# A change to a kernel

A Trainium2 kernel in raw Bass. Each change is traced through the code before it is run; then its result is given, and at the end why.

## The inputs

From the reference program:

~~~python
D_MODEL = 1024
BATCH = 1
SEQ = 128
DEPTH = 2
DEC_BATCH = 1
DEC_SEQ = 1024
PAST_LEN = 128
GRID_W = 64
HEAD_DIM = 64
H_ATTN = 6
KV_ATTN = 2
H_MLSTM = 4
H_NBHD = 6
D_FF = 4 * D_MODEL
Q_BLOCK = 128
MLSTM_CHUNK = 64
NA_ROWS = 8
NA_COLS = 16
ROPE_THETA = 10000.0
EPS = 1e-6
N_MOD = 6
W_ATTN = H_ATTN * HEAD_DIM
W_KV = KV_ATTN * HEAD_DIM
W_MLSTM = H_MLSTM * HEAD_DIM
W_NBHD = H_NBHD * HEAD_DIM
MIX_WIDTH = W_ATTN + W_MLSTM + W_NBHD
N_GATES = 4 * H_MLSTM
IN_SPLITS = (W_ATTN, W_KV, W_KV, W_MLSTM, W_MLSTM, W_MLSTM, W_MLSTM, N_GATES, W_NBHD, W_NBHD, W_NBHD)
IN_WIDTH = sum(IN_SPLITS)
kernel_name = "hybrid_diffusion_gqa_mlstm_natten_step"
~~~

The reference program's inputs, by name, type and shape:

~~~text
x_prompt: float32 [1, 128, 1024]
x_sample: float32 [1, 1024, 1024]
c: float32 [1, 1024]
cache_k_attn: float32 [1, 2, 128, 2, 64]
cache_v_attn: float32 [1, 2, 128, 2, 64]
cache_k_nbhd: float32 [1, 2, 128, 6, 64]
cache_v_nbhd: float32 [1, 2, 128, 6, 64]
state_mlstm_C: float32 [1, 2, 2, 4, 64, 64]
state_mlstm_n: float32 [1, 2, 2, 4, 64]
state_mlstm_m: float32 [1, 2, 2, 4]
c_ctx: float32 [1024]
w_ada: float32 [2, 1024, 6144]
b_ada: float32 [2, 6144]
g_pre_mix: float32 [2, 1024]
g_post_mix: float32 [2, 1024]
g_pre_ffn: float32 [2, 1024]
g_post_ffn: float32 [2, 1024]
w_in: float32 [2, 1024, 2832]
q_norm_attn: float32 [2, 64]
k_norm_attn: float32 [2, 64]
mlstm_gate_bias: float32 [2, 16]
mlstm_out_norm: float32 [2, 4, 64]
nbhd_rel_bias: float32 [2, 6, 15, 31]
w_out: float32 [2, 1024, 1024]
w_ffn_up: float32 [2, 1024, 4096]
w_ffn_down: float32 [2, 4096, 1024]
~~~

## The kernel

This version passes the check below. Parts that the changes do not touch are left out, as marked.

~~~python
from contextlib import ExitStack
import concourse.bass as bass
import concourse.mybir as mybir
import numpy as np
ALU = mybir.AluOpType
ACT = mybir.ActivationFunctionType
AX = mybir.AxisListType
F32 = mybir.dt.float32
F32R = mybir.dt.float32r
P = 128
D = 1024
KD = D // P
DEPTH = 2
LAT = 8
NT = LAT + 1
PROMPT = LAT
TOK = NT * P
CTX_SLOT = 8
PROMPT_SLOT = 9
NSLOT = 10
HD = 64
# ... lines 22 to 33 left out
VA = HD + 1
# ... lines 35 to 37 left out
BIAS_U = 18
BIAS_DR = 20
BIAS_W = 2 * GRID_W - 1
# ... lines 41 to 46 left out
def shape_constants():
    f = np.float32
    ident = np.eye(P, dtype=f)
# ... lines 50 to 62 left out
    causal = np.zeros((P, 2, P), f)
    causal[:, 0] = np.where(s[:, None] <= s[None, :], 0, NEG)
    causal[:, 1] = np.where(s[:, None] >= s[None, :], 0, NEG)
    window = np.full((P, WIN_TYPES, WIN_ROWS, GRID_W), NEG, f)
    for t in (0, 1, 2, 6, 7):
        for p in range(P):
            r, c = 2 * t + p // GRID_W, p % GRID_W
# ... lines 70 to 90 stand in the diff
        self.eng, self.sem, self.n = eng, sem, 0
    def __call__(self, ins):
        self.n += 1
        ins.then_inc(self.sem, 1)
        self.eng.wait_ge(self.sem, self.n)
def build(nc, I, O):
    sems = {}
    with ExitStack() as ctx:
        sem_stack = ExitStack()
        dve_step = act_step = pool_step = None
        def sem(name):
            if name not in sems:
                sems[name] = sem_stack.enter_context(nc.semaphore(name))
            return sems[name]
        def open_section():
# ... lines 106 to 108 left out
            pool_step = Steps(nc.gpsimd, sem("pool_steps"))
# ... lines 110 to 118 left out
        def sb(name, shape, stack=ctx, dtype=F32):
            return stack.enter_context(nc.sbuf_tensor(name, shape, dtype))
        def dram(name, shape):
            return nc.dram_tensor(name, shape, F32, kind="Internal").ap()
        ps = ctx.enter_context(nc.psum_tensor("ps", [P, 8, 512], F32))
        psf = ps[:, :, :].rearrange("p b n -> p (b n)")
        x_dram = dram("x_residual", (TOK, D))
        bias_pitch = BIAS_DR * BIAS_W
        bias_dram = dram("bias_by_column", (DEPTH, 6, GRID_W * bias_pitch))
# ... lines 128 to 139 stand in the diff
        modT = sb("modT", [P, 4, KD, 2])
        gate = sb("gate", [P, 2, 2, D])
        mix = sb("mix", [P, NT, D])
        small = sb("small", [P, 256])
# ... lines 144 to 151 stand in the diff
                sp.dma_start(x_dram[LAT * P:TOK, :], I["x_prompt"]).then_inc(sem("residual_copied"), 16)
                for l in range(DEPTH):
# ... lines 154 to 165 stand in the diff
            def _(act):
                act.dma_start(condT[:, :, :], I["condT"]).then_inc(sem("cond_loaded"), 16)
                act.wait_ge(sem("cond_loaded"), 16)
                act.activation(cond_e[:, :, :], condT[:, :, :], ACT.Exp, scale=-1.0).then_inc(sem("cond_exp"), 1)
# ... lines 170 to 177 left out
        with nc.Fori(0, DEPTH) as l:
            def modulation():
                NC_ = 6 * D // 512
                RING = 3
                with ExitStack() as own:
# ... lines 183 to 187 left out
                    with nc.Block() as block:
                        @block.sync
                        def _(sp):
                            sp.dma_start(row[:, :], I["b_ada"][bass.ds(l, 1), :].to_broadcast([2, 6 * D])).then_inc(sem("mod_rows_loaded"), 16)
                            for s in range(2):
                                sp.dma_start(gpost[:, s, :], I["g_post"][bass.ds(l, 1), s, :].to_broadcast([2, D])).then_inc(sem("mod_rows_loaded"), 16)
# ... lines 194 to 247 left out
            def residual_norm(tag, sub, norm):
                with ExitStack() as own:
                    xt = sb(f"{tag}_x_tiles", [P, 3, D], own)
                    junk = sb(f"{tag}_norm_junk", [P, D], own)
# ... lines 252 to 266 left out
                    with nc.Block() as block:
# ... lines 268 to 285 left out
                        def _(act):
# ... lines 287 to 296 left out
                            def modulate(t):
# ... lines 298 to 301 left out
                                for k in range(4, KD):
                                    a = act.activation(modulated(t, k), psf[:, t % 2 * 1024 + k * P:t % 2 * 1024 + (k + 1) * P],
                                                       ACT.Identity, bias=modT[:, 2 * norm, k, c:c + 1],
                                                       scale=modT[:, 2 * norm + 1, k, c:c + 1])
# ... lines 306 to 329 left out
                        def _(dve):
# ... lines 331 to 353 left out
                            def low_part(t):
                                dve.wait_ge(hi_done, t + 1)
                                tt = slice(t * P, (t + 1) * P)
# ... lines 357 to 379 left out
            def attention(tag, units, own, n_bias_cols):
                nu = len(units)
                P_sb = sb(f"{tag}_probs", [P, 2, NT * P], own)
                PT = sb(f"{tag}_probsT", [P, 2, NT * P], own)
# ... lines 384 to 498 left out
            def mixer_a():
                with ExitStack() as own:
# ... lines 501 to 505 left out
                    with ExitStack() as inner:
# ... lines 507 to 515 left out
                        with nc.Block() as block:
# ... lines 517 to 587 left out
                            def _(dve):
# ... lines 589 to 591 left out
                                def norm_and_rotate(t):
# ... lines 593 to 608 left out
                                    for part in range(2):
                                        src = Z[:, t, :].rearrange("p (h f s d) -> p h f s d", f=2, s=2, d=q16)[:, :, :, 1 - part, :]
                                        dst = r2[:, :].rearrange("p (h f s d) -> p h f s d", f=2, s=2, d=q16)[:, :, :, part, :]
# ... lines 612 to 624 left out
                    for t in [PROMPT] + list(range(LAT)):
                        s = key_slot(t)
                        for h in range(6):
                            n = h // 3
                            rows = slice(n * HD, (n + 1) * HD)
# ... lines 630 to 642 left out
            def mixer_c(pair):
                tag = f"c{pair}"
                with ExitStack() as own:
                    QK = sb(f"{tag}_qkT", [P, 2, NSLOT * P], own)
                    V = sb(f"{tag}_v", [P, NSLOT, P], own)
# ... lines 648 to 652 left out
                    with nc.Block() as block:
                        @block.sync
                        def _(sp):
# ... lines 656 to 662 left out
                            for j in range(2):
                                by_column = bias_dram[l, 2 * pair + j, GRID_W - 1:GRID_W - 1 + GRID_W * (bias_pitch - 1)].rearrange("(c j) -> c j", c=GRID_W)
                                for r in range(2):
                                    rows = by_column[:, (1 - r) * BIAS_W:(1 - r + BIAS_U) * BIAS_W].rearrange("c (u k) -> c u k", k=BIAS_W)
# ... lines 667 to 675 left out
                        def _(pe):
# ... lines 677 to 695 left out
                            pe.transpose(ps[:, 7, 0:P], QK[:, 1, PROMPT_SLOT * P:NSLOT * P], ident[:, :]).then_inc(sem(f"{tag}_k_prompt_turned"), 1)
                        @block.scalar
                        def _(act):
                            for j in range(6):
# ... lines 700 to 702 left out
                                if n < 2:
                                    act.mul(QK[:, m, n * 384:(n + 1) * 384], ps[:, j % 3, 0:384], s).then_inc(sem(f"{tag}_qk_copied"), 1)
                                else:
                                    act_step(act.mul(QK[:, m, 768:1024], ps[:, j % 3, 0:256], s))
                                    act.mul(QK[:, m, PROMPT_SLOT * P:NSLOT * P], ps[:, j % 3, 256:384], s).then_inc(sem(f"{tag}_qk_copied"), 1)
# ... lines 708 to 712 left out
                        def _(dve):
                            for t in range(NT):
                                dve.wait_ge(sem(f"{tag}_v_projected"), t + 1)
                                dve.tensor_copy(V[:, key_slot(t), :], ps[:, 3 + t % 3, 0:P]).then_inc(sem(f"{tag}_v_copied"), 1)
                    units = []
                    for t in [PROMPT] + list(range(LAT)):
                        s = key_slot(t)
                        for j in range(2):
                            rows = slice(j * HD, (j + 1) * HD)
# ... lines 722 to 733 left out
                    with nc.Block() as block:
# ... lines 735 to 738 left out
                        def _(pool):
                            pool_step(pool.memset(biased[:, :, WIN:WIN + P], 0.0))
                            for i, u in enumerate(units):
# ... lines 742 to 746 left out
                                u0 = window_start_row(t) - 2 * t + NA_ROWS
                                pool.tensor_tensor(biased[:, u["bias_n"] % 2, 0:WIN], T[:, j, u0 * GRID_W:u0 * GRID_W + WIN],
                                                   window[:, window_type(t), :], ALU.add).then_inc(bias_ready, 1)
# ... lines 750 to 756 stand in the diff
                    HB = sb("b_h_backward", [P, NT, 256], own)
                    cols = sb("b_columns", [P, 4, 2, NT, 4], own)
                    decay = sb("b_decay", [P, 2, 2, NT], own)
                    state = sb("b_state", [P, 2, 2, 2 * VA], own)
                    state_p = sb("b_state_prompt", [P, 2, 2, 2 * VA], own)
                    gn = sb("b_out_norm", [P, 256], own)
                    cuts = ((OFF_B, 256), (OFF_B + 256, 256), (OFF_B + 512, 256), (OFF_B + 768, 272))
                    gbias = small[:, 96:112]
                    with nc.Block() as block:
                        @block.sync
                        def _(sp):
# ... lines 768 to 771 left out
                            sp.dma_start(gbias, I["gate_bias"][bass.ds(l, 1), :].to_broadcast([P, 16])).then_inc(sem("b_rows_loaded"), 16)
                            sp.dma_start(gn[:, :], I["out_norm"][bass.ds(l, 1), :].to_broadcast([P, 256])).then_inc(sem("b_rows_loaded"), 16)
                            sp.wait_ge(sem("b_state_cleared"), 1)
                            for d in range(2):
                                for h in range(4):
                                    pr, j = h // 2, h % 2
                                    rows = slice(j * HD, (j + 1) * HD)
                                    sp.dma_start(state[rows, d, pr, j * VA:j * VA + HD], I["state_C"][l, d, h]).then_inc(sem("b_state_loaded"), 16)
                                    sp.dma_start(state[rows, d, pr, j * VA + HD:(j + 1) * VA], I["state_n"][l, d, h]).then_inc(sem("b_state_loaded"), 16)
                            sp.wait_ge(sem("b_rows_loaded"), 32)
                            sp.wait_ge(sem("b_state_loaded"), 16 * 16)
                        @block.gpsimd
# ... lines 784 to 791 stand in the diff
                            for j in range(6):
                                m, n = j // 3, j % 3
                                if j >= 4:
                                    pe.wait_ge(sem("b_copied"), j - 3)
                                for k in range(KD):
# ... lines 797 to 803 stand in the diff
                                pe.wait_ge(sem(f"b_w_loaded{c % 2}"), 16 * (c // 2 + 1))
                                n = cuts[c][1]
                                for t in range(NT):
                                    j = 6 + (c - 1) * NT + t
                                    pe.wait_ge(sem("b_copied"), j - 3)
# ... lines 809 to 813 left out
                                pe.sem_inc(sem("b_w_used"), 1)
                            for t in range(NT):
                                if t >= 2:
                                    pe.wait_ge(sem("b_kT_copied"), t - 1)
# ... lines 818 to 821 left out
                        def _(act):
                            for j in range(6 + 3 * NT):
# ... lines 824 to 827 left out
                                else:
                                    c, t = (j - 6) // NT + 1, (j - 6) % NT
                                    if c == 1:
                                        a = act.mul(K[:, t, :], ps[:, j % 4, 0:256], SCALE)
                                    elif c == 2:
                                        a = act.copy(V[:, t, :, 0:HD], ps[:, j % 4, 0:256].rearrange("p (h d) -> p h d", d=HD))
# ... lines 834 to 845 stand in the diff
                    B_, A_, M_, WI, AE, FA, FM = (rows_of(i) for i in range(7))
                    LF = B_
                    small_rows = hflat[0:36, 7 * TOK:7 * TOK + 64]
# ... lines 849 to 854 stand in the diff
                    with ExitStack() as inner:
# ... lines 856 to 861 stand in the diff
                                sp.wait_ge(sem("b_m_cleared"), 1)
                                for d in range(2):
                                    sp.dma_start(m_in[32 * d:32 * d + 4, 0:1], I["state_m"][l, d]).then_inc(sem("b_m0_loaded"), 16)
                                sp.wait_ge(sem("b_m0_loaded"), 32)
                                sp.wait_ge(sem("b_stabiliser_done"), 1)
                                for d in range(2):
                                    sp.dma_start(O["new_m"][l, d], m_out[32 * d:32 * d + 4, PROMPT:NT]).then_inc(sem("b_m_stored"), 16)
# ... lines 869 to 877 stand in the diff
                                act_step(act.activation(e1[:, :, :], e1[:, :, :], ACT.Exp, scale=-1.0))
                                act.activation(e1[:, :, :], e1[:, :, :], ACT.Ln, bias=1.0).then_inc(sem("b_gate_ln"), 1)
                                act.wait_ge(sem("b_arguments"), 1)
                                act_step(act.activation(WI, WI, ACT.Exp))
                                act_step(act.activation(AE, AE, ACT.Exp))
                                act_step(act.activation(B_, B_, ACT.Exp))
                                act_step(act.activation(dec, dec, ACT.Exp))
                                act.sem_inc(sem("b_exponentials"), 1)
                            @block.vector
                            def _(dve):
# ... lines 888 to 892 left out
                                dve.sem_inc(sem("b_gate_abs"), 1)
                                dve.wait_ge(sem("b_gate_ln"), 1)
                                for d in range(2):
                                    dve_step(dve.tensor_copy(gI[:, :, 32 * d:32 * d + 4], r4[:, :, d, 0, :]))
                                    dve_step(dve.scalar_tensor_tensor(gF[:, :, 32 * d:32 * d + 4], r4[:, :, d, 1, :], 0.0, e4[:, :, d, :],
                                                                      ALU.min, ALU.subtract))
                                dve.sem_inc(sem("b_gates_ready"), 1)
                                dve.wait_ge(sem("b_gates_turned"), 1)
                                for b, dst in ((0, A_), (3, LF)):
                                    src = psf[0:36, b * 512:b * 512 + TOK]
                                    dve_step(dve.tensor_copy(dst[0:4, :], src[0:4, :]))
# ... lines 904 to 918 stand in the diff
                                dve_step(dve.tensor_tensor(W3, m_in.unsqueeze(2).to_broadcast([36, NT, P]), M3, ALU.subtract))
                                dve_step(dve.tensor_tensor(E3, A3, mlast.unsqueeze(2).to_broadcast([36, NT, P]), ALU.subtract))
                                dve_step(dve.scalar_tensor_tensor(B_, B_, -1.0, M_, ALU.mult, ALU.subtract))
                                dve_step(dve.tensor_tensor(dec, m_in, mlast, ALU.subtract))
                                dve.sem_inc(sem("b_arguments"), 1)
# ... lines 924 to 935 left out
                                dve.sem_inc(sem("b_rows_ready"), 1)
# ... lines 937 to 941 left out
                                for d in range(2):
                                    src = ps[:, 4 + d, 0:4 * NT].rearrange("p (j c) -> p j c", j=4)
                                    for j in range(2):
                                        rows = slice(j * HD, (j + 1) * HD)
                                        dve.tensor_copy(decay[rows, d, :, :], src[rows, j:4:2, :])
                            @block.tensor
                            def _(pe):
# ... lines 949 to 954 left out
                                for q, src in enumerate((FA, FW[:, :], M_, A_)):
                                    for t in range(NT):
                                        for d in range(2):
                                            o = q % 2 * 64 + t * 4
                                            r = slice(32 * d, 32 * d + 4)
                                            pe.transpose(ps[:, q // 2 * 2 + d, o:o + 4], src[r, t * P:(t + 1) * P], ident[r, r])
                                for d in range(2):
                                    r = slice(32 * d, 32 * d + 4)
                                    mm = pe.matmul(ps[:, 4 + d, 0:4 * NT], ones[r, :], dec_diag[r, :], start=True, stop=True)
# ... lines 964 to 1023 stand in the diff
                        def _(act):
# ... lines 1025 to 1078 stand in the diff
                            for d in range(2):
                                for h in range(4):
                                    pr, j = h // 2, h % 2
                                    rows = slice(j * HD, (j + 1) * HD)
                                    sp.dma_start(O["new_C"][l, d, h], state_p[rows, d, pr, j * VA:j * VA + HD]).then_inc(sem("b_state_stored"), 16)
# ... lines 1084 to 1120 stand in the diff
                w_out = I["w_out"][l].rearrange("(k p) n -> p k n", p=P)
                with ExitStack() as own:
                    raw = sb("w_out_raw", [P, 2, KD, CUT], own)
                    w_hi = sb("w_out_hi", [P, 2, KD, CUT], own, F32R)
                    w_lo = sb("w_out_lo", [P, 2, KD, CUT], own, F32R)
                    with nc.Block() as block:
# ... lines 1127 to 1133 left out
                        def _(pe):
# ... lines 1135 to 1140 left out
                            for c in range(NCUT):
                                pe.wait_ge(sem("o_w_lo"), c + 1)
                                for t in range(NT):
# ... lines 1144 to 1148 left out
                                    tt = slice(t * P, (t + 1) * P)
# ... lines 1150 to 1155 left out
                        def _(dve):
                            def weights(c):
                                dve.wait_ge(sem("o_w_hi"), c + 1)
                                dve.tensor_tensor(w_lo[:, c % 2, :, :], raw[:, c % 2, :, :], w_hi[:, c % 2, :, :].bitcast(F32),
                                                  ALU.subtract).then_inc(sem("o_w_lo"), 1)
                            weights(0)
                            for t in range(NT):
                                tt = slice(t * P, (t + 1) * P)
                                dve.wait_ge(sem("o_mix_hi"), t + 1)
                                dve.tensor_tensor(lo[:, :, tt], psf[:, t % 2 * 1024:t % 2 * 1024 + 1024].rearrange("p (k n) -> p k n", n=P),
                                                  hi[:, :, tt].bitcast(F32), ALU.subtract).then_inc(sem("o_mix_lo"), 1)
# ... lines 1167 to 1360 left out
~~~

## The check

Each version is built for the chip and then run in the instruction-level simulator with its race detector on. The run must end, and the outputs must be finite and agree with the reference within bounds. A version can fail by a data race, a semaphore race, a deadlock, NaN or inf, wrong values, a read of memory that it has not written, or a refusal by the build. The simulator fills memory that was never written with NaN and refuses most reads of bytes that still belong to an earlier tile.

## Change 1, to the kernel above

~~~diff
--- before.py
+++ after.py
@@ -70,21 +70,18 @@
             rs = min(max(r - NA_ROWS // 2, 0), ROWS - NA_ROWS) - window_start_row(t)
             cs = min(max(c - NA_COLS // 2, 0), GRID_W - NA_COLS)
             window[p, window_type(t), rs:rs + NA_ROWS, cs:cs + NA_COLS] = 0
-    neg_select = np.zeros((36, 4, P), f)
+    neg_select = np.zeros((P, 2, 4, P), f)
     diagonal = np.zeros((36, 4, NT), f)
     for j in range(4):
-        for b in (0, 32):
-            neg_select[b + j, j] = -1
-            diagonal[b + j, j] = 1
-    blocks = np.zeros((P, 2, 2, VA), f)
-    blocks[:HD, :, 0] = 1
-    blocks[HD:, :, 1] = 1
+        for d in range(2):
+            neg_select[32 * d + j, d, j] = -1
+            diagonal[32 * d + j, j] = 1
     cond_select = np.zeros((2, 2, P), f)
     cond_select[0, 0] = cond_select[1, 1] = 1
     return {
         "ident": ident, "cos": cos.copy(), "sin": sin.copy(), "causal": causal,
         "window": window.reshape(P, WIN_TYPES * WIN), "neg_select": neg_select,
-        "diagonal": diagonal, "blocks": blocks.reshape(P, 4 * VA), "cond_select": cond_select,
+        "diagonal": diagonal, "cond_select": cond_select,
     }
 class Steps:
     def __init__(self, eng, sem):
@@ -128,12 +125,10 @@
         bias_copied = ctx.enter_context(nc.semaphore("bias_copied"))
         ident = sb("ident_sb", [P, P])
         causal = sb("causal_sb", [P, 2, P])
-        neg_select = sb("neg_select_sb", [36, 4, P])
+        neg_select = sb("neg_select_sb", [P, 2, 4, P])
         diagonal = sb("diagonal_sb", [36, 4, NT])
-        blocks = sb("blocks_sb", [P, 4 * VA])
         cond_select = sb("cond_select_sb", [2, 2, P])
         ones = sb("ones", [36, P])
-        zeros = sb("zeros", [36, P])
         minus_half = sb("minus_half", [P, NT * 4])
         condT = sb("condT", [P, KD, 2])
         cond_e = sb("cond_e", [P, KD, 2])
@@ -144,8 +139,8 @@
         with nc.Block() as block:
             @block.sync
             def _(sp):
-                for k, t in (("ident", ident[:, :]), ("causal", causal[:, :, :]), ("neg_select", neg_select[:, :, :]),
-                             ("diagonal", diagonal[:, :, :]), ("blocks", blocks[:, :]),
+                for k, t in (("ident", ident[:, :]), ("causal", causal[:, :, :]), ("neg_select", neg_select[:, :, :, :]),
+                             ("diagonal", diagonal[:, :, :]),
                              ("cond_select", cond_select[:, :, :])):
                     sp.dma_start(t, I[k]).then_inc(sem("constants_loaded"), 16)
                 sp.dma_start(x_dram[0:LAT * P, :], I["x_sample"]).then_inc(sem("residual_copied"), 16)
@@ -154,12 +149,11 @@
                     for h in range(6):
                         sp.dma_start(bias_dram[l, h].rearrange("(c j) -> c j", c=GRID_W),
                                      I["bias_rows"][l, h:h + 1, :].to_broadcast([GRID_W, bias_pitch])).then_inc(bias_copied, 16)
-                sp.wait_ge(sem("constants_loaded"), 6 * 16)
+                sp.wait_ge(sem("constants_loaded"), 5 * 16)
                 sp.wait_ge(sem("residual_copied"), 2 * 16)
             @block.gpsimd
             def _(pool):
                 pool.memset(ones[:, :], 1.0)
-                pool.memset(zeros[:, :], 0.0)
                 pool.memset(small[:, :], 0.0)
                 pool.memset(minus_half[:, :], -0.5)
             @block.scalar
@@ -750,7 +744,7 @@
             def mixer_b():
                 with ExitStack() as own:
                     qT = sb("b_qT", [P, 2, TOK], own)
-                    kT = sb("b_kT", [P, 2, TOK], own)
+                    kT = sb("b_kT", [P, 2, 2, TOK], own)
                     K = sb("b_k", [P, NT, 256], own)
                     OG = sb("b_og", [P, NT, 272], own)
                     V = sb("b_v", [P, NT, 4, VA], own)
@@ -784,8 +778,10 @@
                         def _(pool):
                             pool_step(pool.memset(state[:, :, :, :], 0.0))
                             pool.sem_inc(sem("b_state_cleared"), 1)
-                            pool.memset(state_p[:, :, :, :], 0.0)
-                            pool.memset(V[:, :, :, HD:VA], 1.0)
+                            pool_step(pool.memset(state_p[:, :, :, :], 0.0))
+                            pool_step(pool.memset(kT[HD:P, :, 0, :], 0.0))
+                            pool_step(pool.memset(kT[0:HD, :, 1, :], 0.0))
+                            pool_step(pool.memset(V[:, :, :, HD:VA], 1.0))
                         @block.tensor
                         def _(pe):
                             pe.wait_ge(sem("b_w_loaded0"), 16)
@@ -797,7 +793,6 @@
                                     mm = pe.matmul(ps[:, j % 4, 0:384], ring[:, 0, k, m * P:(m + 1) * P], hT[:, k, n * 384:(n + 1) * 384],
                                                    start=(k == 0), stop=(k == KD - 1))
                                 mm.then_inc(sem("b_projected"), 1)
-                            mm = None
                             pe.wait_ge(sem("b_projected"), 6)
                             pe.sem_inc(sem("b_w_used"), 1)
                             for c in range(1, 4):
@@ -834,12 +829,23 @@
                                     else:
                                         a = act.copy(OG[:, t, :], ps[:, j % 4, 0:272])
                                 a.then_inc(sem("b_copied"), 1)
+                            for t in range(NT):
+                                act.wait_ge(sem("b_copied"), 6 + 2 * NT + t + 1)
+                                act.activation(OG[:, t, 0:256], OG[:, t, 0:256], ACT.Exp, scale=-1.0).then_inc(sem("b_sigmoid_exp"), 1)
                         @block.vector
                         def _(dve):
                             for t in range(NT):
                                 dve.wait_ge(sem("b_k_turned"), t + 1)
-                                dve.tensor_copy(kT[:, :, t * P:(t + 1) * P], ps[:, 4 + t % 2, 0:256].rearrange("p (m n) -> p m n", m=2)
-                                                ).then_inc(sem("b_kT_copied"), 1)
+                                for j in range(2):
+                                    rows = slice(j * HD, (j + 1) * HD)
+                                    a = dve.tensor_copy(kT[rows, :, j, t * P:(t + 1) * P], ps[rows, 4 + t % 2, 0:256].rearrange("p (m n) -> p m n", m=2))
+                                a.then_inc(sem("b_kT_copied"), 1)
+                            o = OG[:, :, 0:256]
+                            dve.wait_ge(sem("b_rows_loaded"), 32)
+                            dve.wait_ge(sem("b_sigmoid_exp"), NT)
+                            dve_step(dve.tensor_scalar(o, o, 1.0, None, ALU.add))
+                            dve_step(dve.reciprocal(o, o))
+                            dve_step(dve.tensor_tensor(o, o, gn[:, :].unsqueeze(1).to_broadcast([P, NT, 256]), ALU.mult))
                     hflat = hT[:, :, :].rearrange("p k t -> p (k t)")
                     def rows_of(i):
                         return hflat[0:36, i * TOK:(i + 1) * TOK]
@@ -849,6 +855,8 @@
                     m_in = small_rows[:, 0:NT]
                     m_out = small_rows[:, 16:16 + NT]
                     dec = small_rows[:, 32:32 + NT]
+                    a_max = small_rows[:, 48:48 + NT]
+                    b_last = hflat[0:36, 7 * TOK + 104:7 * TOK + 104 + NT]
                     dec_diag = hflat[0:36, 7 * TOK + 64:7 * TOK + 64 + 4 * NT]
                     gI = hflat[:, 7 * TOK + 128:7 * TOK + 128 + 9 * 36].rearrange("p (t c) -> p t c", c=36)
                     gF = hflat[:, 7 * TOK + 128 + 9 * 36:7 * TOK + 128 + 18 * 36].rearrange("p (t c) -> p t c", c=36)
@@ -856,6 +864,7 @@
                         raw = sb("b_gates", [P, NT, 16], inner)
                         e1 = sb("b_gate_e", [P, NT, 8], inner)
                         FW = sb("b_rows_wi", [36, TOK], inner)
+                        carry_limit = sb("b_carry_limit", [36, TOK], inner)
                         with nc.Block() as block:
                             @block.sync
                             def _(sp):
@@ -869,9 +878,14 @@
                                 sp.wait_ge(sem("b_m_stored"), 32)
                             @block.gpsimd
                             def _(pool):
-                                pool_step(pool.memset(hflat[:, 0:8 * TOK], 0.0))
+                                pool_step(pool.memset(hflat[:, 6 * TOK:8 * TOK], 0.0))
                                 pool.sem_inc(sem("b_m_cleared"), 1)
+                                pool_step(pool.memset(hflat[0:36, 0:5 * TOK], 0.0))
                                 pool.sem_inc(sem("b_rows_cleared"), 1)
+                                pool_step(pool.memset(FA, 1.0))
+                                pool_step(pool.memset(FA.rearrange("p (t n) -> p t n", n=P)[:, :, 0:1], 0.0))
+                                pool_step(pool.tensor_scalar(carry_limit[:, :], FA, 2e38, -1e38, ALU.mult, ALU.add))
+                                pool.sem_inc(sem("b_carry_ready"), 1)
                             @block.scalar
                             def _(act):
                                 act.wait_ge(sem("b_gate_abs"), 1)
@@ -904,15 +918,18 @@
                                     for a, z in ((0, LAT * P), (LAT * P, TOK)):
                                         dve_step(dve.tensor_copy(dst[32:36, a:z], src[32:36, a:z][:, ::-1]))
                                 dve.wait_ge(sem("b_m0_loaded"), 32)
-                                for c in range(NT):
-                                    s = slice(c * P, (c + 1) * P)
-                                    last = slice((c + 1) * P - 1, (c + 1) * P)
-                                    dve_step(dve.tensor_tensor_scan(B_[:, s], LF[:, s], zeros[:, :], 0.0, ALU.add, ALU.add))
-                                    dve_step(dve.tensor_tensor(A_[:, s], A_[:, s], B_[:, s], ALU.subtract))
-                                    dve_step(dve.tensor_tensor_scan(M_[:, s], A_[:, s], A_[:, s], m_in[:, c:c + 1], ALU.max, ALU.max))
-                                    dve_step(dve.tensor_tensor(m_out[:, c:c + 1], B_[:, last], M_[:, last], ALU.add))
-                                    if c < LAT - 1:
-                                        dve_step(dve.tensor_copy(m_in[:, c + 1:c + 2], m_out[:, c:c + 1]))
+                                dve.wait_ge(sem("b_carry_ready"), 1)
+                                dve_step(dve.tensor_tensor_scan(B_, FA, LF, 0.0, ALU.mult, ALU.add))
+                                dve_step(dve.tensor_tensor(A_, A_, B_, ALU.subtract))
+                                in_chunks = [x.rearrange("p (t n) -> p t n", n=P) for x in (A_, B_, WI)]
+                                dve_step(dve.tensor_reduce(a_max, in_chunks[0], AX.X, ALU.max))
+                                dve_step(dve.tensor_copy(b_last, in_chunks[1][:, :, P - 1]))
+                                dve_step(dve.tensor_tensor_scan(m_out[:, 0:LAT], a_max[:, 0:LAT], b_last[:, 0:LAT], m_in[:, 0:1], ALU.max, ALU.add))
+                                dve_step(dve.tensor_tensor_scan(m_out[:, LAT:NT], a_max[:, LAT:NT], b_last[:, LAT:NT], 0.0, ALU.max, ALU.add))
+                                dve_step(dve.tensor_copy(m_in[:, 1:LAT], m_out[:, 0:LAT - 1]))
+                                dve_step(dve.tensor_copy(WI, A_))
+                                dve_step(dve.tensor_tensor(in_chunks[2][:, :, 0], in_chunks[0][:, :, 0], m_in, ALU.max))
+                                dve_step(dve.tensor_tensor_scan(M_, carry_limit[:, :], WI, 0.0, ALU.min, ALU.max))
                                 dve.sem_inc(sem("b_stabiliser_done"), 1)
                                 M3, A3, W3, E3 = (x.rearrange("p (t n) -> p t n", n=P) for x in (M_, A_, WI, AE))
                                 mlast = M3[:, :, P - 1]
@@ -964,60 +981,58 @@
                                 mm.then_inc(sem("b_columns_turned"), 1)
                     E4 = sb("b_e", [P, 2, 512], own)
                     W4 = sb("b_w", [P, 2, 512], own)
-                    J4 = sb("b_inter", [P, 4 * VA], own)
-                    N4 = sb("b_num", [P, 4 * VA], own)
-                    KS = sb("b_ks", [P, 256], own)
-                    U4 = sb("b_update", [P, 4 * VA], own)
+                    J4 = sb("b_inter", [P, 2, 4 * VA], own)
+                    N4 = sb("b_num", [P, 2, 4 * VA], own)
+                    KS = sb("b_ks", [P, 2, 256], own)
                     dn = small[:, 112:116]
                     rdn = small[:, 116:120]
                     work = []
                     for c in range(LAT):
                         work += [(0, c, c), (1, LAT - 1 - c, c)]
                     work += [(0, PROMPT, PROMPT), (1, PROMPT, PROMPT)]
+                    nw = len(work)
                     qA, qWI, qEM, qAE = range(4)
-                    def place(h):
-                        return (h % 2 * 2 + h // 2) * P
+                    m_rows = hflat[:, 6 * TOK:7 * TOK]
                     with nc.Block() as block:
                         @block.tensor
                         def _(pe):
                             def scores(i):
                                 d, t, c = work[i]
+                                tt = slice(t * P, (t + 1) * P)
                                 if i >= 2:
                                     pe.wait_ge(sem("b_weighted"), i - 1)
-                                tt = slice(t * P, (t + 1) * P)
                                 for h in range(4):
-                                    r = slice(h % 2 * HD, (h % 2 + 1) * HD)
-                                    pe.matmul(ps[:, i % 2 * 2 + h % 2, h // 2 * P:(h // 2 + 1) * P], kT[r, h // 2, tt], qT[r, h // 2, tt], start=True, stop=True)
-                                r = slice(32 * d, 32 * d + 4)
+                                    mm = pe.matmul(ps[:, i % 2, h * P:(h + 1) * P], kT[:, h // 2, h % 2, tt], qT[:, h // 2, tt], start=True, stop=True)
+                                mm.then_inc(sem("b_scores"), 1)
                                 if i >= 1:
                                     pe.wait_ge(sem("b_masked"), i)
                                 for h in range(4):
-                                    mm = pe.matmul(ps[:, 4, place(h):place(h) + P], neg_select[r, h, :], FM[r, tt], start=True, stop=True)
-                                mm.then_inc(sem("b_scores"), 1)
+                                    mm = pe.matmul(ps[:, 2, h * P:(h + 1) * P], neg_select[:, d, h, :], m_rows[:, tt], start=True, stop=True)
+                                mm.then_inc(sem("b_stabiliser_spread"), 1)
                             def apply(i):
                                 d, t, c = work[i]
                                 st = state_p if t == PROMPT else state
                                 tt = slice(t * P, (t + 1) * P)
-                                if i >= 1:
-                                    pe.wait_ge(sem("b_combined"), i)
-                                if i >= 2 and t != PROMPT:
+                                if i >= 2:
+                                    pe.wait_ge(sem("b_combined"), i - 1)
                                     pe.wait_ge(sem("b_state_new"), i - 1)
                                 for pr in range(2):
-                                    pe.matmul(ps[:, 6, pr * 2 * VA:(pr + 1) * 2 * VA], qT[:, pr, tt], st[:, d, pr, :], start=True, stop=True)
+                                    mm = pe.matmul(ps[:, 3 + i % 2, pr * 2 * VA:(pr + 1) * 2 * VA], qT[:, pr, tt], st[:, d, pr, :], start=True, stop=True)
+                                mm.then_inc(sem("b_inter_done"), 1)
                                 pe.wait_ge(sem("b_weighted"), i + 1)
                                 for h in range(4):
-                                    mm = pe.matmul(ps[:, 5, h * VA:(h + 1) * VA], W4[:, i % 2, place(h):place(h) + P], V[:, t, h, :], start=True, stop=True)
+                                    mm = pe.matmul(ps[:, 5 + i % 2, h * VA:(h + 1) * VA], W4[:, i % 2, h * P:(h + 1) * P], V[:, t, h, :], start=True, stop=True)
                                 mm.then_inc(sem("b_applied"), 1)
                                 pe.wait_ge(sem("b_keys_scaled"), i + 1)
                                 if i >= 1:
-                                    pe.wait_ge(sem("b_update_read"), i)
+                                    pe.wait_ge(sem("b_state_new"), i)
                                 for pr in range(2):
-                                    mm = pe.matmul(ps[:, 7, pr * 2 * VA:(pr + 1) * 2 * VA], KS[:, pr * P:(pr + 1) * P],
+                                    mm = pe.matmul(ps[:, 7, pr * 2 * VA:(pr + 1) * 2 * VA], KS[:, i % 2, pr * P:(pr + 1) * P],
                                                    V[:, t, 2 * pr:2 * pr + 2, :].rearrange("p h d -> p (h d)"), start=True, stop=True)
                                 mm.then_inc(sem("b_updated"), 1)
                             scores(0)
-                            for i in range(len(work)):
-                                if i + 1 < len(work):
+                            for i in range(nw):
+                                if i + 1 < nw:
                                     scores(i + 1)
                                 apply(i)
                         @block.scalar
@@ -1025,54 +1040,65 @@
                             for i, (d, t, c) in enumerate(work):
                                 act.wait_ge(sem("b_masked"), i + 1)
                                 for h in range(4):
-                                    a = act.activation(E4[:, i % 2, place(h):place(h) + P], E4[:, i % 2, place(h):place(h) + P], ACT.Exp,
+                                    a = act.activation(E4[:, i % 2, h * P:(h + 1) * P], E4[:, i % 2, h * P:(h + 1) * P], ACT.Exp,
                                                        bias=cols[:, qA, d, t, h:h + 1])
                                 a.then_inc(sem("b_exp"), 1)
+                                act.wait_ge(sem("b_inter_done"), i + 1)
+                                if i >= 2:
+                                    act.wait_ge(sem("b_combined"), i - 1)
+                                for h in range(4):
+                                    a = act.mul(J4[:, i % 2, h * VA:(h + 1) * VA], ps[:, 3 + i % 2, h * VA:(h + 1) * VA], cols[:, qWI, d, t, h:h + 1])
+                                a.then_inc(sem("b_inter_scaled"), 1)
                         @block.gpsimd
                         def _(pool):
                             for i, (d, t, c) in enumerate(work):
-                                if i >= 1:
-                                    pool.wait_ge(sem("b_updated"), i)
-                                pool.tensor_tensor(KS[:, :].rearrange("p (h d) -> p h d", d=HD), K[:, t, :].rearrange("p (h d) -> p h d", d=HD),
+                                if i >= 2:
+                                    pool.wait_ge(sem("b_updated"), i - 1)
+                                pool.tensor_tensor(KS[:, i % 2, :].rearrange("p (h d) -> p h d", d=HD), K[:, t, :].rearrange("p (h d) -> p h d", d=HD),
                                                    cols[:, qAE, d, t, :].unsqueeze(2).to_broadcast([P, 4, HD]), ALU.mult).then_inc(sem("b_keys_scaled"), 1)
                         @block.vector
                         def _(dve):
                             def mask(i):
                                 d, t, c = work[i]
-                                dve.wait_ge(sem("b_scores"), i + 1)
+                                dve.wait_ge(sem("b_stabiliser_spread"), i + 1)
                                 if i >= 2:
                                     dve.wait_ge(sem("b_weighted"), i - 1)
-                                dve.tensor_tensor(E4[:, i % 2, :].rearrange("p (h t) -> p h t", h=4), ps[:, 4, :].rearrange("p (h t) -> p h t", h=4),
+                                dve.tensor_tensor(E4[:, i % 2, :].rearrange("p (h t) -> p h t", h=4), ps[:, 2, :].rearrange("p (h t) -> p h t", h=4),
                                                   causal[:, d:d + 1, :].to_broadcast([P, 4, P]), ALU.add).then_inc(sem("b_masked"), 1)
-                            mask(0)
-                            for i, (d, t, c) in enumerate(work):
-                                if i + 1 < len(work):
-                                    mask(i + 1)
+                            def weight(i):
                                 dve.wait_ge(sem("b_exp"), i + 1)
                                 if i >= 2:
                                     dve.wait_ge(sem("b_applied"), i - 1)
-                                dve.tensor_tensor(W4[:, i % 2, :].rearrange("p (j n) -> p j n", j=2), ps[:, i % 2 * 2:i % 2 * 2 + 2, 0:256],
-                                                  E4[:, i % 2, :].rearrange("p (j n) -> p j n", j=2), ALU.mult).then_inc(sem("b_weighted"), 1)
+                                dve.tensor_tensor(W4[:, i % 2, :], ps[:, i % 2, :], E4[:, i % 2, :], ALU.mult).then_inc(sem("b_weighted"), 1)
+                            def finish(i):
+                                d, t, c = work[i]
+                                N3 = N4[:, i % 2, :].rearrange("p (h d) -> p h d", d=VA)
+                                dve.wait_ge(sem("b_inter_scaled"), i + 1)
                                 dve.wait_ge(sem("b_applied"), i + 1)
-                                J3 = J4[:, :].rearrange("p (h d) -> p h d", d=VA)
-                                N3 = N4[:, :].rearrange("p (h d) -> p h d", d=VA)
-                                dve_step(dve.tensor_tensor(J3, ps[:, 6, 0:4 * VA].rearrange("p (h d) -> p h d", d=VA),
-                                                           cols[:, qWI, d, t, :].unsqueeze(2).to_broadcast([P, 4, VA]), ALU.mult))
-                                dve_step(dve.tensor_tensor(N4[:, :], ps[:, 5, 0:4 * VA], J4[:, :], ALU.add))
-                                dve.sem_inc(sem("b_combined"), 1)
+                                dve.tensor_tensor(N4[:, i % 2, :], ps[:, 5 + i % 2, 0:4 * VA], J4[:, i % 2, :], ALU.add).then_inc(sem("b_combined"), 1)
+                                dve.wait_ge(sem("b_updated"), i + 1)
+                                st = state_p if t == PROMPT else state
+                                for pr in range(2):
+                                    for j in range(2):
+                                        rows, cc = slice(j * HD, (j + 1) * HD), slice(j * VA, (j + 1) * VA)
+                                        o = pr * 2 * VA
+                                        a = dve.scalar_tensor_tensor(st[rows, d, pr, cc], st[rows, d, pr, cc], decay[rows, d, pr, c:c + 1],
+                                                                     ps[rows, 7, o + j * VA:o + (j + 1) * VA], ALU.mult, ALU.add)
+                                a.then_inc(sem("b_state_new"), 1)
+                                dve.wait_ge(sem("b_combined"), i + 1)
                                 dve_step(dve.scalar_tensor_tensor(dn, N3[:, :, HD], -1.0, N3[:, :, HD], ALU.mult, ALU.max))
                                 dve_step(dve.tensor_tensor(dn, dn, cols[:, qEM, d, t, :], ALU.max))
                                 dve_step(dve.reciprocal(rdn, dn))
                                 dst = (HB[:, t, :] if d else mix[:, t, 384:640]).rearrange("p (h d) -> p h d", d=HD)
-                                dve.tensor_tensor(dst, N3[:, :, 0:HD], rdn.unsqueeze(2).to_broadcast([P, 4, HD]), ALU.mult)
-                                dve.wait_ge(sem("b_updated"), i + 1)
-                                dve_step(dve.tensor_tensor(U4[:, :], ps[:, 7, 0:4 * VA], blocks[:, :], ALU.mult))
-                                dve.sem_inc(sem("b_update_read"), 1)
-                                st = state_p if t == PROMPT else state
-                                for pr in range(2):
-                                    dve_step(dve.scalar_tensor_tensor(st[:, d, pr, :], st[:, d, pr, :], decay[:, d, pr, c:c + 1],
-                                                                      U4[:, pr * 2 * VA:(pr + 1) * 2 * VA], ALU.mult, ALU.add))
-                                dve.sem_inc(sem("b_state_new"), 1)
+                                dve_step(dve.tensor_tensor(dst, N3[:, :, 0:HD], rdn.unsqueeze(2).to_broadcast([P, 4, HD]), ALU.mult))
+                            mask(0)
+                            for i in range(nw):
+                                if i + 1 < nw:
+                                    mask(i + 1)
+                                weight(i)
+                                if i >= 1:
+                                    finish(i - 1)
+                            finish(nw - 1)
                         @block.sync
                         def _(sp):
                             sp.wait_ge(sem("b_state_new"), len(work))
@@ -1084,37 +1110,30 @@
                                     sp.dma_start(O["new_n"][l, d, h], state_p[rows, d, pr, j * VA + HD:(j + 1) * VA]).then_inc(sem("b_state_stored"), 16)
                             sp.wait_ge(sem("b_state_stored"), 16 * 16)
                     with nc.Block() as block:
-                        junk = E4
+                        h = mix[:, :, 384:640]
+                        h4 = h.rearrange("p t (h d) -> p t h d", d=HD)
                         ss = small[:, 120:120 + 4 * NT].rearrange("p (t h) -> p t h", h=4)
                         rs = small[:, 160:160 + 4 * NT].rearrange("p (t h) -> p t h", h=4)
+                        squares = hflat[:, 0:NT * 256].rearrange("p (t d) -> p t d", d=256)
                         @block.scalar
                         def _(act):
-                            for t in range(NT):
-                                act.activation(OG[:, t, 0:256], OG[:, t, 0:256], ACT.Exp, scale=-1.0).then_inc(sem("b_sigmoid_exp"), 1)
+                            act.wait_ge(sem("b_directions_added"), 1)
+                            act.activation(squares, h, ACT.Square).then_inc(sem("b_out_squared"), 1)
                         @block.gpsimd
                         def _(pool):
-                            pool.wait_ge(sem("b_out_summed"), NT)
+                            pool.wait_ge(sem("b_out_summed"), 1)
                             pool_step(pool.tensor_scalar(rs, ss, 1.0 / HD, EPS, ALU.mult, ALU.add))
                             pool_step(pool.tensor_tensor(rs, rs, minus_half[:, 0:4 * NT].rearrange("p (t h) -> p t h", h=4), ALU.pow))
                             pool.sem_inc(sem("b_out_rstd"), 1)
                         @block.vector
                         def _(dve):
-                            for t in range(NT):
-                                h = mix[:, t, 384:640]
-                                dve_step(dve.tensor_tensor(h, h, HB[:, t, :], ALU.add))
-                                dve_step(dve.tensor_tensor(junk[:, t % 2, 0:256], h, h, ALU.mult))
-                                dve_step(dve.tensor_reduce(ss[:, t, :], junk[:, t % 2, 0:256].rearrange("p (h d) -> p h d", d=HD), AX.X, ALU.add))
-                                dve.sem_inc(sem("b_out_summed"), 1)
-                                dve.wait_ge(sem("b_sigmoid_exp"), t + 1)
-                                o = OG[:, t, 0:256]
-                                dve_step(dve.tensor_scalar(o, o, 1.0, None, ALU.add))
-                                dve_step(dve.reciprocal(o, o))
-                                dve_step(dve.tensor_tensor(o, o, gn[:, :], ALU.mult))
-                                dve_step(dve.tensor_tensor(h, h, o, ALU.mult))
+                            dve.tensor_tensor(h, h, HB[:, :, :], ALU.add).then_inc(sem("b_directions_added"), 1)
+                            dve.wait_ge(sem("b_out_squared"), 1)
+                            dve.tensor_reduce(ss, squares.rearrange("p t (h d) -> p t h d", d=HD), AX.X, ALU.add).then_inc(sem("b_out_summed"), 1)
+                            dve_step(dve.tensor_tensor(h, h, OG[:, :, 0:256], ALU.mult))
                             dve.wait_ge(sem("b_out_rstd"), 1)
                             for t in range(NT):
-                                h3 = mix[:, t, 384:640].rearrange("p (h d) -> p h d", d=HD)
-                                dve.tensor_tensor(h3, h3, rs[:, t, :].unsqueeze(2).to_broadcast([P, 4, HD]), ALU.mult)
+                                dve.tensor_tensor(h4[:, t, :, :], h4[:, t, :, :], rs[:, t, :].unsqueeze(2).to_broadcast([P, 4, HD]), ALU.mult)
             def out_projection():
                 CUT = 256
                 NCUT = D // CUT
~~~

### Trace

**Step 1. The diff, hunk by hunk.**
- Constants: `neg_select` becomes `[P, 2, 4, P]`; `blocks` goes.
- Setup: buffers `blocks` and `zeros` go; the wait becomes `5 * 16`.
- `mixer_b` buffers: `kT` is `[P, 2, 2, TOK]`, with two added memsets of it.
- Projection block: `mm = None` goes. ACT gains the sigmoid exp and DVE the rest of the sigmoid on `OG`. The kT copy is split in two.
- Row views `a_max` and `b_last` are added.
- Stabiliser: `carry_limit` and semaphore `b_carry_ready` are new, memsets are narrowed, and whole-row scans replace the chunk loop.
- Main block: PSUM banks are renumbered, `J4`, `N4` and `KS` get two slots, `U4` goes, semaphores `b_stabiliser_spread`, `b_inter_done` and `b_inter_scaled` come in, and DVE runs a delayed `finish`.
- Output block: per-tile work becomes whole-tensor work through `squares`.

**Step 2. Constants.** The load tuple now holds ident, causal, neg_select, diagonal and cond_select: five DMAs, 80 counts, and the wait asks for 80. Printed uses of `blocks` and `zeros` are all removed; uses in left-out lines cannot be seen.

**Step 3. kT.** Does the padding meet the copies? Copy j=0 writes rows 0–63 of slot 0, and the memset `kT[HD:P, :, 0, :]` covers rows 64–127 of slot 0. Copy j=1 mirrors this. They are disjoint and together cover every byte. The score product over 128 rows of `kT[:, h // 2, h % 2, tt]` and `qT[:, h // 2, tt]` sums only head h's rows, the rest being zero times finite data. Only the second copy increments `b_kT_copied`; the Trainium skill calls VectorE's queue strict FIFO, so the first copy is behind the same signal.

**Step 4. Sigmoid in the first block.** ACT step j = 6+2·9+t writes `OG[:, t, :]` and leaves `b_copied` at 6+18+t+1, exactly the value waited for: 25 at t=0, 33 at t=8. DVE waits `b_sigmoid_exp` 9 and `b_rows_loaded` 32 (gbias and gn, both full counts). The three in-place ops are stepped. Columns 256–271, the raw gates, stay untouched.

**Step 5. Memsets of hflat.** TOK is 1152. The first clears rows 6 and 7 on all partitions, so `m_in`, `gI`, `gF` and FM start at zero before `b_m_cleared`. The second clears rows 0–4 (B, A, M, WI, AE) on 36 partitions before `b_rows_cleared`. Row 5 (FA) is filled with 1, and column 0 of each chunk with 0, each stepped, before `b_carry_ready`, which DVE waits for. The wait on `b_rows_cleared` is not printed; its meaning still covers the rows it used to gate, except FA, which has its own semaphore. Views: `dec_diag` ends at offset 100, `b_last` takes 104–112, `gI` starts at 128, and `a_max` takes 48–56. No overlap.

**Step 6. Scans by hand.**
- B: `FA * state + LF`. At a chunk start 0·state+LF gives LF; afterwards it sums. This equals the old per-chunk prefix sum.
- `m_out[c] = max(a_max[c], state) + b_last[c]`, starting at `m_in[:, 0:1]`. The old code added `B_last` to a max over the chunk and m_in: the same. The prompt starts at 0.0; the old loop wrote m_in columns 1–7 only, so column 8 was its cleared zero.
- M: `max(min(limit, state), WI)`. The limit is 2e38−1e38 = 1e38 inside a chunk and −1e38 at its start, which drops the old state. WI's first column is max(A, m_in), so the carry is seeded. Both constants are finite in fp32.
- WI is reused as scratch, then rewritten by `W3`, after M has finished under `dve_step`.
- Operands all start at partition 0, so no two SBUF inputs sit in different quadrants.

**Step 7. The spread matmul.** `neg_select[:, d, h, :]` against `m_rows` now contracts 128 partitions. Could a row outside 0–3 and 32–35 be NaN, making 0·NaN? Row 6 was cleared on all 128 partitions by `hflat[:, 6 * TOK:8 * TOK]`, and FM writes stay within 36 partitions of finite rows. The −1 sits at 32·d+j, the right row.

**Step 8. PSUM banks in the main block.** Scores use 0/1, spread 2, inter 3/4, applied 5/6, update 7. Widths are 512 floats at most for scores and spread, 260 for the others. Every matmul starts and stops alone, so cleared bits hurt nothing.
- Bank i%2: `scores(i)` waits `b_weighted` i−1, that is `weight(i-2)`.
- Bank 2: waits `b_masked` i, that is `mask(i-1)`.
- Banks 3/4 and 5/6: `apply(i)` waits `b_combined` i−1. That add itself waited for `b_inter_scaled`, so ACT's read of bank 3/4 is behind it.
- Bank 7: waits `b_state_new` i; the update ops that read it precede that increment in DVE's queue.
- `weight(i)` no longer waits on `b_scores`; the chain `b_exp`, `b_masked`, `b_stabiliser_spread` ends on a matmul after the scores, and MATMULs complete in program order.

**Step 9. SBUF slots.** KS: pool waits `b_updated` i−1, so update i−2 has read it. J4: ACT waits `b_combined` i−1. W4: `b_applied` i−1. E4: `b_weighted` i−1. N4's earlier readers are DVE's own stepped ops. State: work i and i−2 share a direction, and `apply(i)` waits `b_state_new` i−1. `finish(i)` writes it after `b_updated` i+1, which follows the inter matmuls on PE. Off-diagonal blocks were cleared and are never written, so dropping the mask is sound.

**Step 10. Does the cycle of waits close?** PE: scores(0), scores(1), apply(0), scores(2), apply(1). ACT exp(0) needs mask(0); then inter(0), issued after scores(1), which needs only `b_masked` 1. DVE mask(1), weight(0) release apply(0). DVE i=1: mask(2) needs scores(2), after apply(0), which is released. weight(1), then finish(0) gives `b_state_new` 1, which apply(1)'s update needs. Middle, i=8: mask(9) needs apply(7), which needs weight(7) and finish(6), both in DVE trip 7. Last: i=17 has no mask; weight(17), finish(16), then finish(17) with `b_updated` 18. `b_state_new` reaches 18 = len(work). No cycle.

**Step 11. Operands.** `act.mul(J4..., ps..., cols[...])` takes a per-partition factor; the Trainium skill allows an ACTIVATE scale as a per-partition pointer. Whether this builder's `mul` passes it is not printed. The state update slices with j=1 start at partition 64 in all operands alike.

**Step 12. Output block.** DVE adds HB, ACT squares into `hflat[:, 0:2304]`, and DVE reduces after `b_out_squared`. The overwrite of `h` by OG comes after ACT's read. The pool waits 1, matching the single increment. The last multiplies wait `b_out_rstd`, and `h` is stepped. No later printed line needs that part of hflat.

**Step 13. Space.** kT adds 9216 bytes, `neg_select` 2048, and J4, N4 and KS 3104; U4, blocks and zeros give back 2592. `carry_limit` is live only before E4 and its neighbours. The total cannot be formed from printed lines.

**Step 14. Weighing.** No fault followed from any step. Residual doubt lies in space, hidden uses of removed names, and the `mul` factor. The riskiest new access is the 128-partition read of `m_rows`, closed by `pool.memset(hflat[:, 6 * TOK:8 * TOK], 0.0)`. The forecast is a pass.

Verdict before the run: it passes the check (chance of passing: 83 in 100).

### Result

The version passed the check.

## Why change 1 passed

A near version failed with a data race:

~~~text
RaceCondition: Serialization hazard (Pool instruction with Q7 core 4 writing SBUF partitions 64-79 then Pool instruction with Q7 core 0 writing SBUF partitions 64-79): the earlier instruction is Pool instruction #106 and engine Pool is only synchronized with Pool instructions through #105 when the current instruction issues; two Q7 cores both reading, or both writing, the same 16 SBUF partitions at the same time can corrupt data and hang the Pool engine (seen on trn2 hardware). Make the Pool engine wait for the earlier instruction's completion before it issues the current one.
Earlier instruction:
[cut]
~~~

From that version to this one:

~~~diff
--- before.py
+++ after.py
@@ -779,8 +779,8 @@
                             pool_step(pool.memset(state[:, :, :, :], 0.0))
                             pool.sem_inc(sem("b_state_cleared"), 1)
-                            pool.memset(state_p[:, :, :, :], 0.0)
-                            pool.memset(kT[HD:P, :, 0, :], 0.0)
-                            pool.memset(kT[0:HD, :, 1, :], 0.0)
-                            pool.memset(V[:, :, :, HD:VA], 1.0)
+                            pool_step(pool.memset(state_p[:, :, :, :], 0.0))
+                            pool_step(pool.memset(kT[HD:P, :, 0, :], 0.0))
+                            pool_step(pool.memset(kT[0:HD, :, 1, :], 0.0))
+                            pool_step(pool.memset(V[:, :, :, HD:VA], 1.0))
                         @block.tensor
                         def _(pe):
@@ -794,5 +794,4 @@
                                                    start=(k == 0), stop=(k == KD - 1))
                                 mm.then_inc(sem("b_projected"), 1)
-                            mm = None
                             pe.wait_ge(sem("b_projected"), 6)
                             pe.sem_inc(sem("b_w_used"), 1)
~~~

The easiest place to break is the Pool run that clears `state_p`, the padding of `kT` and the ones column of `V`. In a Pool compute instruction the Q7 cores are counted from the operand's start partition. `pool.memset(state_p[:, :, :, :], 0.0)` starts at 0, so core 4 writes partitions 64-79. `kT[HD:P, :, 0, :]` starts at 64, so core 0 writes those partitions. The Trainium skill's GPSIMD page says consecutive Pool instructions are no barrier between the cores.

The near version left these memsets bare. Its message has core 4 then core 0, both writing 64-79, with Pool synchronized only through #105. The pair is likely `state_p` then `kT[HD:P, :, 0, :]`, since only the latter puts core 0 on those partitions there. The buffers differ; the message's rule concerns the same 16 partitions, not the same bytes.

Here `pool_step(pool.memset(state_p[:, :, :, :], 0.0))` waits for completion first. The step on `kT[HD:P, :, 0, :]` also keeps the full-height `V` memset off its cores: core 0, then core 4, on 64-79. `kT[0:HD, :, 1, :]` uses partitions 0-63, disjoint from its predecessor's. The `mm = None` line emits nothing.

On a chip. No chip run of this version is shown, and a pass in the simulator leaves that open.

The trace in hindsight. The pass was forecast without its main reason: step 3 tested the `kT` memsets for overlapping bytes against the DVE copies, and no step asked which Q7 core serves partition 64 in neighbouring Pool instructions. The `pool_step` wrappers there went unremarked. Steps 8 to 10 do close the bank, slot and wait-cycle risks, and step 7 closes its NaN question, but the near run shows that the named riskiest access, `m_rows`, was not the place where a close version broke. The result settles the doubts left open on space (step 13), hidden uses of `blocks` and `zeros` (step 2) and the `mul` factor (step 11), all of which rested on unseen lines or builder behaviour.

To carry over. When a change adds a Pool compute instruction whose operand starts at a partition other than 0, count the Q7 cores from that start and check that a completion wait or an explicit drain stands between it and each neighbouring Pool instruction where another core serves the same 16 partitions, both reading or both writing them, even if the buffers differ.
